# A change to a kernel

A Trainium2 kernel in raw Bass. Each change is traced through the code before it is run; then its result is given, and at the end why.

## The inputs

From the reference program:

~~~python
D_MODEL = 1024
BATCH = 1
SEQ = 256
DEPTH = 2
N_HEADS = 8
N_KV_HEADS = 2
HEAD_DIM = 64
ATTN_WIDTH = N_HEADS * HEAD_DIM
KV_WIDTH = N_KV_HEADS * HEAD_DIM
WINDOW = 128
ROT_DIM = HEAD_DIM // 4
ROPE_THETA = 500000.0
HGRN_HEADS = 4
HGRN_HEAD_DIM = 128
HGRN_WIDTH = HGRN_HEADS * HGRN_HEAD_DIM
CHUNK = 64
NORM_EPS = 1e-6
MASK_VALUE = -1e30
SPLITS = (ATTN_WIDTH, KV_WIDTH, KV_WIDTH, ATTN_WIDTH,
          HGRN_WIDTH, HGRN_WIDTH, HGRN_WIDTH, HGRN_WIDTH,
          D_MODEL, D_MODEL)
IN_WIDTH = 2 * ATTN_WIDTH + 2 * KV_WIDTH + 4 * HGRN_WIDTH + 2 * D_MODEL
DEPTH_2 = 1
N_ATT_HEADS = 8
ATT_WIDTH = N_ATT_HEADS * HEAD_DIM
Q_BLOCK = 128
CONV_WIDTH = 512
CONV_K = 3
N_GROUPS = 4
EXPERTS_PER_GROUP = 4
N_EXPERTS = N_GROUPS * EXPERTS_PER_GROUP
TOP_K_IN_GROUP = 2
D_EXPERT = 256
PLE_DIM = 256
EPS = 1e-6
NEG_INF = -1e30
PROJ_SIZES = (ATT_WIDTH, ATT_WIDTH, ATT_WIDTH, N_ATT_HEADS,
              CONV_WIDTH, CONV_WIDTH, CONV_WIDTH, D_MODEL, D_MODEL)
def setup_inputs(seed=0):
    out = dict(first_inputs(seed))
    for name, value in second_inputs(seed + 1).items():
        if name != "x":
            out[name + "_2"] = value
    return out
def setup_inputs(seed=0):
    import zlib
    import numpy as np
    out = dict(_drawn_inputs(seed))
    spreads = {}
    factors = {'attn_sinks': 8.0,
     'lb_logits': 6.515,
     'q_norm_g_2': 3.968,
     'k_norm_g_2': 4.785,
     'b_rg_2': 3.176,
     'b_re_2': 21.435,
     'ple_norm_g_2': 6.364}
    for name, (base, spread) in spreads.items():
        noise = np.random.default_rng([zlib.crc32(name.encode()), seed]).standard_normal(out[name].shape)
        drawn = base * np.exp(spread * noise) if base else spread * noise
        out[name] = __import__('jax').numpy.asarray(drawn.astype(out[name].dtype))
    for name, factor in factors.items():
        out[name] = (out[name] * factor).astype(out[name].dtype)
    return out
~~~

## The kernel

This version passes the check below. Parts that the changes do not touch are left out, as marked.

~~~python
from contextlib import ExitStack
import numpy as np
import concourse.bass as bass
from concourse import mybir
F32 = mybir.dt.float32
F32R = mybir.dt.float32r
I32 = mybir.dt.int32
U8 = mybir.dt.uint8
ALU = mybir.AluOpType
ACT = mybir.ActivationFunctionType
AX = mybir.AxisListType.X
P = 128
TT = 2
D = 1024
HEAD = 64
KT = D // P
W = 512
RING = 3
# ... lines 19 to 32 left out
NT1 = len(B1_TILES)
# ... lines 34 to 42 left out
T2 = 2 * NT1
TM = T2 + NT2
# ... lines 45 to 74 left out
        self.first = first
        n = len(names)
        self.per = [(n + (p == first)) // 2 for p in range(2)]
    def turn(self, name, layer=0):
        i = self.names.index(name)
        pair = (self.first + i) % 2
        return pair, layer * self.per[pair] + self.base[pair] + i // 2 + 1
# ... lines 82 to 90 left out
AUX1 = Turns(JOBS1, [0, 1], 1)
AUX2 = Turns(JOBS2, [AUX1.base[p] + 2 * AUX1.per[p] for p in range(2)], 1)
# ... lines 93 to 105 left out
def build(nc, A, out):
    ctx = ExitStack()
    with ctx:
# ... lines 109 to 129 left out
        a_tok = sb("a_tok", [P, TT, W])
        v_sb = sb("v_sb", [P, TT, P])
        vh = sb("vh", [P, TT, W])
        qTh = sb("qTh", [P, 1024])
# ... lines 134 to 153 left out
        gain = sb("gain", [P, KT])
# ... lines 155 to 218 left out
        k2 = kTh
# ... lines 220 to 248 left out
        by_size, minus_at, order, before = part(582, 4), part(586, 4), part(590, 4), part(594, 4)
# ... lines 250 to 255 left out
        mm = [ctx.enter_context(nc.psum_tensor(f"mm{i}", [P, 1024], F32)) for i in range(2)]
        aux = [ctx.enter_context(nc.psum_tensor(f"aux{i}", [P, 1024], F32)) for i in range(2)]
        raw_loaded = [sem(f"raw_loaded{i}") for i in range(RING + 1)]
        hi_split, lo_split, tile_done = sem("hi_split"), sem("lo_split"), sem("tile_done")
# ... lines 260 to 267 left out
        names = ("ident_ready", "iota_ready", "amask_ready", "cols_ready", "setup_pe", "lb_in", "lb_exp",
# ... lines 269 to 277 left out
                 "ffn_gain_in", "iota_done", "consts_ready", "ghot_ready", "rank_ready", "order_ready", "at_ready", "order_chain", "pick_ready", "slot_diag_ready",
                 "weights_ready", "slots_ready", "slots_taken", "gather_ready", "ple_done", "ple_taken",
                 "sil_ready", "hid_ready", "eT_ready", "eT_hi_ready", "eT_lo_ready", "y_hi_ready", "y_lo_ready",
                 "scatter_ready", "tail_T_ready", "pg_half",
                 "pg_ready", "final_ready", "out_done", "selneg_ready", "tri_ready", "setup_chain", "angle_chain", "level_seen", "load_begun", "first_loaded0", "first_loaded1", "first_loaded2", "first_loaded3", "quarter_hi", "quarter_lo", "half_loaded", "half_hi", "half_lo",
                 "dve_chain", "act_chain", "pool_chain")
        S = {n: sem(n) for n in names}
        block = ctx.enter_context(nc.Block())
        def tile_width(tile):
# ... lines 287 to 296 left out
        def load_rows(engine, some, loaded):
            for name, src in some:
                a = COL_AT[name]
                dst = colrows[a:a + COL_COUNT[name], :]
                if src.shape[1] < P:
                    dst = dst.rearrange("r (two c) -> r two c", two=2)
                    src = src.unsqueeze(1).broadcast_to([1, 2, HEAD])
                engine.dma_start(dst, src).then_inc(loaded, 16)
# ... lines 305 to 310 left out
        def _(sp):
            def load(t, halves, sofar):
# ... lines 313 to 319 stand in the diff
                    sp.dma_start(dst, src).then_inc(raw_loaded[slot(t)], 16)
                sp.dma_start(*second).then_inc(raw_loaded[slot(t)], 16)
            def halves(t, tile, layer=None):
                matrix, k0, nk, col, width = tile
                w = A[matrix] if layer is None else A[matrix][layer]
                src = w[k0 * P:(k0 + nk) * P, col:col + width].rearrange("(k p) n -> p k n", p=P)
                dst = raws[slot(t)][:, 0:nk * width].rearrange("p (k n) -> p k n", n=width)
                return [(dst[:, 0:nk // 2], src[:, 0:nk // 2]), (dst[:, nk // 2:nk], src[:, nk // 2:nk])]
            def load_late(t, halves_):
                if slot_before(t) is not None:
                    sp.wait_ge(lo_split, RING + slot_before(t) + 1)
                else:
                    sp.wait_ge(S["router_ready"], 1)
                for dst, src in halves_:
                    sp.dma_start(dst, src).then_inc(raw_loaded[slot(t)], 16)
            def expert_halves(t, e, part):
                if part == "down":
                    src = A["w_down_2"][e].rearrange("(p k) n -> p (k n)", k=2)
# ... lines 338 to 349 left out
            for h in range(2):
                sp.dma_start(f_bias[64 * h:64 * h + 8, :], A["b_f_2"].unsqueeze(1)).then_inc(S["f_bias_in"], 16)
            for a, n, src in ((8, 4, A["b_rg_2"]), (12, 16, A["b_re_2"])):
                sp.dma_start(bias[:, a:a + n], src.partition_broadcast(P)).then_inc(in_small, 16)
            sp.dma_start(wf[:], A["w_in_2"][:, 1536:1544].rearrange("(k p) n -> p k n", p=P)).then_inc(in_small, 16)
            sp.dma_start(wr[:, :, 0:4], A["w_rg_2"].rearrange("(k p) n -> p k n", p=P)).then_inc(in_small, 16)
            sp.dma_start(wr[:, :, 4:20], A["w_re_2"].rearrange("(k p) n -> p k n", p=P)).then_inc(in_small, 16)
            for i in range(NT2):
                load(T2 + i, halves(T2 + i, B2_TILES[i]), T2 + i)
                if i == 0:
                    sp.wait_ge(hT_lo_ready, 4 * KT)
                    sp.dma_start(fw, A["final_norm_w"].partition_broadcast(P)).then_inc(in_fw, 16)
                if i == 1:
                    sp.wait_ge(S["b_ready"], 2)
                    sp.dma_start(p_tok, A["p_2"].rearrange("(t p) n -> p t n", p=P)).then_inc(in_p, 16)
            src = A["w_ple_2"].rearrange("(k p) n -> p k n", p=P)
            dst = raws[slot(TM)].rearrange("p (k n) -> p k n", n=D)
            load_late(TM, [(dst[:, k], src[:, k]) for k in range(2)])
            sp.wait_ge(S["order_ready"], 1)
            first = []
            for key in EXPERT_TILES:
# ... lines 371 to 376 left out
                if t == TM + 1:
                    sp.wait_ge(lo_split, RING + slot_before(t) + 1)
                    for k in range(4):
                        for dst, src in pieces:
                            c = slice(k * 256, (k + 1) * 256)
                            sp.dma_start(dst[:, c], src[:, c]).then_inc(S["first_loaded%d" % k], 16)
                    sp.sem_inc(raw_loaded[slot(t)], 32)
# ... lines 384 to 387 left out
            for c in range(2):
                for tt in range(TT):
                    sp.wait_ge(S["final_ready"], 2 * c + tt + 1)
                    sp.dma_start(out[tt * P:(tt + 1) * P, c * W:(c + 1) * W], x[:, tt, c * W:(c + 1) * W]
                                 ).then_inc(S["out_done"], 16)
            sp.wait_ge(S["out_done"], 64)
        @block.gpsimd
        def _(pool):
            angle_count = [0]
            def step(ins):
                angle_count[0] += 1
                ins.then_inc(S["angle_chain"], 1)
                pool.wait_ge(S["angle_chain"], angle_count[0])
# ... lines 401 to 456 left out
            pool.affine_select(out=sel3, in_=sel3, compare_op=ALU.not_equal, fill=-1.0, base=-64,
                               pattern=[[-1, 8], [0, P]], channel_multiplier=1).then_inc(S["selneg_ready"], 1)
            pool.affine_select(out=tri[:, 0:P], in_=tri[:, 0:P], compare_op=ALU.is_ge, fill=0.0, base=0,
                               pattern=[[1, P]], channel_multiplier=-1).then_inc(S["tri_ready"], 1)
# ... lines 461 to 473 left out
        def _(pe):
# ... lines 475 to 486 left out
            def use_tile(t, sofar, body, n, width=2048, first_half=None):
                if first_half is None:
                    pe.wait_ge(lo_split, sofar + (RING + 1))
                body(tile_parts(t, n, width)).then_inc(tile_done, 1)
# ... lines 491 to 495 left out
            def first_products(dst, w, acts, acts_wait, first_half):
                pe.wait_ge(S["half_hi"], first_half)
# ... lines 498 to 504 left out
                pe.wait_ge(S["half_lo"], first_half)
# ... lines 506 to 509 left out
            def group_T(tiles, first, sofar, acts, turn, acts_wait=None, between=None, mid=None, first_half=None):
                pair, value = turn
                pe.wait_ge(mm_free[pair], value)
                for j in range(len(tiles)):
                    def body(parts):
                        for k in range(4):
                            if first_half is not None and j == 0 and k == 2:
# ... lines 517 to 522 stand in the diff
                                continue
                            if acts_wait is not None:
                                acts_wait(j * 4 + k)
                            for c in range(4):
                                last = products_T(mm[pair][:, c * 256:(c + 1) * 256], parts, k, c,
# ... lines 528 to 534 stand in the diff
                pair, value = turn
                banks, free = (aux, aux_free) if in_aux else (mm, mm_free)
                n_tiles = len(tiles)
                for j, tile in enumerate(tiles):
                    nk, n = tile[2], tile[4]
                    if j == 0:
# ... lines 541 to 550 stand in the diff
                                lhs_wait(j * 4 + k)
                            for tt in range(TT):
                                last = products(banks[pair][:, tt * W:tt * W + n], lhs, j * 4 + k, tt,
# ... lines 554 to 560 stand in the diff
                pair, value = turn
                pe.wait_ge(aux_free[pair], value)
# ... lines 563 to 574 left out
            def spread_r(turn, n):
                pe.wait_ge(S["diag_ready"], n)
                ps = begin(turn)
                for tt in range(TT):
                    last = pe.matmul(ps[:, tt * P:(tt + 1) * P], ones[:], diag[:, tt, :], start=True, stop=True)
                end(turn, last)
# ... lines 581 to 624 left out
            with pe.Fori(0, 2) as L:
                def job(name):
                    return AUX1.turn(name, L)
                def level(j):
                    name = f"L{j}"
                    pe.wait_ge(S["W_ready"], level_count(j, L))
                    ps = begin(job(name))
                    e = E[j % 2 == 0] if j != "pair" else None
                    if j == 8:
                        for h in range(4):
                            last = pe.matmul(ps[:, h * P:(h + 1) * P], e[:, h * 256:h * 256 + P],
                                             e[:, h * 256 + P:h * 256 + 256], start=True, stop=True)
                    else:
                        a, b = (fT, logf) if j == "pair" else (e, e)
                        for i in range(8):
                            last = pe.matmul(ps[:, i * P:(i + 1) * P], a[:, i * P:(i + 1) * P], b[:, i * P:(i + 1) * P],
                                             start=True, stop=True)
                    end(job(name), last)
# ... lines 643 to 671 left out
                def b_transposes():
                    pe.wait_ge(S["b_ready"], L + 1)
                    transposes(job("BT"), [b_tok[:, tt * W + c * P:tt * W + (c + 1) * P] for c in range(4) for tt in range(TT)])
                def a_transposes():
                    pe.wait_ge(S["a_ready"], L + 1)
                    transposes(job("AT"), [a_tok[:, tt, c * P:(c + 1) * P] for c in range(4) for tt in range(TT)])
                def col_transposes():
# ... lines 679 to 685 stand in the diff
                         14: [lambda: pvs(0), lambda: scores(2)],
                         15: [lambda: p_transposes(job("P1"), 1, L), lambda: level(7)],
                         16: [lambda: pvs(1), lambda: level(8)],
                         17: [lambda: p_transposes(job("P2"), 2, L), hgrn_out],
                         18: [lambda: pvs(2)], 19: [b_transposes], 20: [a_transposes],
                         28: [lambda: x_transposes(job("N0"), 0, L * 2 + 3)]}
                def between_from(first):
                    def between(j):
                        for f in after.get(first + j, ()):
# ... lines 695 to 697 left out
                for i, name in enumerate(GROUPS1[:11]):
                    form = group_T if name in ("fh", "qh", "ga0", "ga1", "gb0", "gb1") else group
# ... lines 700 to 706 stand in the diff
                for i, name in enumerate(("a0", "a1", "b0", "b1")):
# ... lines 708 to 711 left out
                    group_T(B1_TILES[t:t + 1], t, L * NT1 + t, aT if i < 2 else bT, MM1.turn(name, L))
                    t += 1
                for i, name in enumerate(("o0", "o1")):
                    group(B1_TILES[t:t + 2], t, L * NT1 + t, hT, AUX1.turn("O0", L) if i == 0 else MM1.turn(name, L),
                          hT_part(L * 2 + 1) if i == 0 else None, between_from(t), in_aux=i == 0)
                    if i == 0:
                        pe.sem_inc(aux_ready[AUX1.turn("O0")[0]], 1)
                    t += 2
            def job(name):
                return AUX2.turn(name)
# ... lines 722 to 735 left out
            def scores2(u):
                if u == 0:
# ... lines 738 to 740 left out
                    pe.wait_ge(S["selneg_ready"], 1)
# ... lines 742 to 754 left out
            after = {1: [forget_logits], 3: [lambda: spread_r(job("RB"), 3)], 4: [q2_transposes],
# ... lines 756 to 761 left out
            def between_from(first):
                def between(j):
                    for f in after.get(first + j, ()):
# ... lines 765 to 767 left out
            for i, name in enumerate(GROUPS2[:10]):
# ... lines 769 to 775 stand in the diff
                    pe.wait_ge(S["bT_lo_ready"], 3)
                if i == 2:
                    pe.wait_ge(S["aT_lo_ready"], 3)
                group_T(B2_TILES[t:t + 1], T2 + t, T2 + t, bT if i < 2 else aT, MM2.turn(name), between=between_from(t))
                t += 1
            for i, name in enumerate(("o0", "o1")):
                group(B2_TILES[t:t + 2], T2 + t, T2 + t, hT, MM2.turn(name), hT_part(5) if i == 0 else None,
# ... lines 783 to 813 left out
            pe.wait_ge(lo_split, TM + RING + 1)
# ... lines 815 to 846 left out
            def up(s, part):
                t = AT_TILE["up%d" % part, s]
                if s > 0:
                    pe.wait_ge(lo_split, t + RING + 1)
# ... lines 851 to 856 left out
                for k in range(4):
                    if s == 0:
                        pe.wait_ge(hT_lo_ready, 6 * KT + 4 * part + k + 1)
                        if k < 3:
                            pe.wait_ge(S["quarter_lo"], 3 * part + k + 1)
                        else:
                            pe.wait_ge(lo_split, t + RING + 1)
# ... lines 864 to 882 left out
            def down(s):
                t = AT_TILE["down", s]
                pe.wait_ge(lo_split, t + RING + 1)
# ... lines 886 to 925 left out
            for c in range(2):
                bank = aux[0] if c == 0 else mm[0]
                for j in range(2):
                    t = TG + 2 * c + j
                    def body(parts):
# ... lines 931 to 947 left out
        def _(act):
# ... lines 949 to 961 left out
            def hi(t, width, sofar, loads):
                act.wait_ge(raw_loaded[slot(t)], loads)
                act.wait_ge(tile_done, sofar + 1)
                act.activation(w_hi[:, slot(t), 0:width], raw[:, slot(t), 0:width], ACT.Copy).then_inc(hi_split, 1)
            def hi_in_halves(t, sofar, loads, n):
                act.wait_ge(S["half_loaded"], n * 16 + 16)
                act.wait_ge(tile_done, sofar + 1)
                act.activation(w_hi[:, slot(t), 0:1024], raw[:, slot(t), 0:1024], ACT.Copy).then_inc(S["half_hi"], 1)
                act.wait_ge(raw_loaded[slot(t)], loads)
                act.activation(w_hi[:, slot(t), 1024:2048], raw[:, slot(t), 1024:2048], ACT.Copy).then_inc(hi_split, 1)
            def squares(h, halves):
                if halves is not None:
# ... lines 974 to 985 left out
            def split_T(turn, h, gains, use):
                pair, value = turn
                act.wait_ge(aux_ready[pair], value)
                for k in range(4):
                    act.activation(hT_hi[:, 4 * h + k, :], aux[pair][:, k * 256:(k + 1) * 256], ACT.Copy,
                                   scale=gains[:, 4 * h + k:4 * h + k + 1]).then_inc(hT_hi_ready, 1)
            def exps(u, n, n_heads):
                act.wait_ge(S["S_ready"], n * 3 + (u + 1))
                w = 1024 // n_heads
                for i in range(n_heads):
                    src = s_ring[:, u % 2, i * w:(i + 1) * w]
# ... lines 997 to 1006 left out
            act.wait_ge(S["gain_now"], 1)
# ... lines 1008 to 1025 stand in the diff
                    act.activation(hst[:, 0:8], hst[:, 8:16], ACT.Exp).then_inc(S["lb_exp"], 1)
                squares(1, L * 2 + 2)
                root()
                def sigmoids():
                    act.wait_ge(S["layer_cols"], L + 1)
# ... lines 1031 to 1036 stand in the diff
                                             bias=lcols[:, h:h + 1])
                    ins.then_inc(S["log_ready"], 1)
                def mm_out(name, dst, event, func=ACT.Copy):
                    pair, value = MM1.turn(name, L)
                    act.wait_ge(S["r_ready"], L + 1)
                    act.wait_ge(tile_done, L * NT1 + (LAST1[name] + RING + 1))
# ... lines 1043 to 1045 left out
                def qh_silu():
                    act.wait_ge(S["qh_scaled"], L + 1)
                    act.activation(qTh[:], qTh[:], ACT.Silu).then_inc(S["qTh_ready"], 1)
# ... lines 1049 to 1051 left out
                def pair_exp():
# ... lines 1053 to 1066 left out
                def q_out():
                    pair, value = MM1.turn("q", L)
                    act.wait_ge(tile_done, L * NT1 + (LAST1["q"] + RING + 1))
# ... lines 1070 to 1092 left out
                def a_split():
                    pair, value = AUX1.turn("AT", L)
                    act.wait_ge(aux_ready[pair], value)
                    act.activation(aT_hi[:, :, :].rearrange("p a b -> p (a b)"), aux[pair][:, :], ACT.Copy
                                   ).then_inc(S["aT_hi_ready"], 1)
# ... lines 1098 to 1104 stand in the diff
                    10: [q_out, lambda: level_exp(5)],
# ... lines 1106 to 1120 left out
                    29: [lambda: act.wait_ge(S["gain_now"], L + 2), lambda: split_T(AUX1.turn("N0", L), 0, gain, L * 2 + 2),
                         lambda: squares(0, L * 2 + 3)],
                }
                for i in range(1, NT1):
                    layer_hi(i + 2)
                    if i == 6:
                        with act.If(L < 1):
                            act.wait_ge(S["rope_in"], 1)
                            act.activation(rope[:, :, :, :].rearrange("p a b c -> p (a b c)"),
                                           rope_t[:, 4:6, :, :].rearrange("p a b c -> p (a b c)"), ACT.Sin
# ... lines 1131 to 1136 stand in the diff
                hi(t, 2048, t, 32 * (t // RING + 1))
# ... lines 1138 to 1144 stand in the diff
            def second_root():
# ... lines 1146 to 1163 left out
            def head_norm(i, name):
                pair, value = MM2.turn(name)
                act.wait_ge(tile_done, LAST2[name] + RING + 1)
                act.wait_ge(S["r_ready"], 4)
                for tt in range(TT):
                    ins = act.activation(E[0][:, tt * W:(tt + 1) * W], mm[pair][:, tt * W:(tt + 1) * W], ACT.Square,
                                         scale=r[:, tt:tt + 1])
                ins.then_inc(S["qsq_ready"], 1)
                act.wait_ge(S["qss_ready"], i + 1)
                act.activation(st[:, 24:40], st[:, 8:24], ACT.Sqrt, bias=one[:, 0:1], scale=1.0 / 64
                               ).then_inc(S["qstd_ready"], 1)
# ... lines 1175 to 1234 left out
            for c in range(2):
                if c == 0:
                    act.wait_ge(S["ple_done"], 1)
                else:
                    act.wait_ge(tile_done, TM + RING + 1)
# ... lines 1240 to 1246 left out
            def high_quarter(t, k):
                ins = act.activation(quarter(his[slot(t)], k), quarter(raws[slot(t)], k), ACT.Copy)
                ins.then_inc(S["quarter_hi"] if k < 3 else hi_split, 1)
            for h in range(2):
                if h == 1:
                    act.wait_ge(tile_done, RING + slot_before(TM + 1) + 1)
# ... lines 1253 to 1259 left out
            act.wait_ge(raw_loaded[slot(TM + 2)], 32 * loads_of(TM + 2))
            act.wait_ge(tile_done, RING + slot_before(TM + 2) + 1)
# ... lines 1262 to 1266 left out
            def silu(s):
                act.wait_ge(tile_done, RING + AT_TILE["up1", s] + 1)
                for w in WINDOWS[s % 4]:
                    src = aux[0][:, w * W:w * W + 256] if s % 4 == 0 else aux[s % 2][:, 0:256]
# ... lines 1271 to 1277 left out
            def eT_high(s):
                act.wait_ge(S["eT_ready"], s + 1)
                dst, src = eT_part(bT_hi if s % 2 else aT_hi, s)
                act.activation(dst, src, ACT.Copy).then_inc(S["eT_hi_ready"], 1)
# ... lines 1282 to 1298 left out
            for h in range(2):
                squares(h, 9 + h)
                act.wait_ge(S["tail_T_ready"], h + 1)
                src = aux[1] if h == 0 else mm[1]
# ... lines 1303 to 1308 left out
            for c in range(2):
                for tt in range(TT):
# ... lines 1311 to 1314 left out
                    act.activation(pg[:, tt, c * W:(c + 1) * W], (aux[0] if c == 0 else mm[0])[:, tt * W:(tt + 1) * W],
                                   ACT.Sigmoid, scale=r[:, tt:tt + 1]).then_inc(S["pg_ready"], 1)
        @block.vector
        def _(dve):
# ... lines 1319 to 1337 left out
            def hold(ins):
                setup_count[0] += 1
                ins.then_inc(S["setup_chain"], 1)
                dve.wait_ge(S["setup_chain"], setup_count[0])
# ... lines 1342 to 1355 left out
            dve.sem_inc(lo_split, RING)
            def low(t, width, sofar):
# ... lines 1358 to 1367 stand in the diff
            link(dve.memset(one[:, 0:1], EPS))
# ... lines 1369 to 1387 left out
            def take_rB(turn):
                pair, value = turn
                dve.wait_ge(aux_ready[pair], value)
                ins = dve.tensor_copy(rB[:], aux[pair][:, 0:TT * P])
                release(ins, aux_free[pair], value)
# ... lines 1393 to 1400 left out
            def rest_T(turn, h, gains, use):
                pair, value = turn
                dve.wait_ge(aux_ready[pair], value)
                for k in range(4):
                    kk = 4 * h + k
                    if k % 2 == 0:
                        dve.wait_ge(hT_hi_ready, use * KT + (kk + 2))
                    dve.scalar_tensor_tensor(out=hT_lo[:, kk, :], in0=aux[pair][:, k * 256:(k + 1) * 256],
                                             scalar=gains[:, kk:kk + 1], in1=hT_hi[:, kk, :].bitcast(F32),
                                             op0=ALU.mult, op1=ALU.subtract).then_inc(hT_lo_ready, 1)
                dve.wait_ge(hT_lo_ready, use * KT + (4 * h + 4))
                dve.sem_inc(aux_free[pair], 1)
# ... lines 1413 to 1417 left out
            def softmax_in(u, n, turn, sinks):
# ... lines 1419 to 1425 left out
                src = aux[pair][:, :].rearrange("p (h k) -> p h k", h=nh)
# ... lines 1427 to 1470 left out
            def add_x(turn, done, c, banks=mm, free=mm_free):
                pair, value = turn
                dve.wait_ge(tile_done, done)
                cs = slice(c * W, (c + 1) * W)
# ... lines 1475 to 1485 stand in the diff
                dve.sem_inc(S["cols_ready"], 1)
# ... lines 1487 to 1514 left out
            dve.sem_clear(S["dve_chain"])
# ... lines 1516 to 1526 stand in the diff
                compute_r(L)
# ... lines 1528 to 1533 left out
                def by_feature_out(name, dst, event=None):
                    scaled(dst, MM1.turn(name, L), L * NT1 + (LAST1[name] + RING + 1), event)
                def f_clamp():
                    take_rB(AUX1.turn("RB", L))
# ... lines 1538 to 1549 stand in the diff
                        ins = dve.tensor_tensor_scan(pre[:, c], segment[:], logf[:, c], 0.0, ALU.mult, ALU.add)
                    link(ins)
                def pair_diffs():
# ... lines 1553 to 1557 left out
                def pair_factors():
# ... lines 1559 to 1561 left out
                    tt_(logf, logf, qTh[:, :], ALU.mult).then_inc(S["W_ready"], 1)
# ... lines 1563 to 1586 left out
                def level_factors(j):
# ... lines 1588 to 1593 left out
                    tt_(half(e, 1), half(e, 1), half(qTh[:, :], 1), ALU.mult).then_inc(S["W_ready"], 1)
                def take_level(j):
                    pair, value = AUX1.turn(f"L{j}", L)
                    dve.wait_ge(aux_ready[pair], value)
                    dve.sem_inc(S["level_seen"], 1)
# ... lines 1599 to 1615 left out
                def k_rope():
                    pair, value = MM1.turn("kv", L)
                    dve.wait_ge(tile_done, L * NT1 + (LAST1["kv"] + RING + 1))
# ... lines 1619 to 1659 left out
                def unit_in(u):
                    softmax_in(u, L, AUX1.turn(f"S{u}", L), sinks)
                def unit_out(u):
                    softmax_out(u, L, AUX1.turn(f"V{u}", L), sinks, z)
                def next_gain():
                    link(dve.tensor_copy(gain[:].unsqueeze(1), gains_all[:, bass.ds(L + 1, 1), :]))
                    dve.sem_inc(S["gain_now"], 1)
# ... lines 1667 to 1673 stand in the diff
                    9: [lambda: take_level(3), lambda: level_factors(4)],
# ... lines 1675 to 1678 left out
                    16: [lambda: take_level(7), lambda: level_factors(8),
                         lambda: by_feature_out("ga0", by_feature(ga, 0), S["gate_in"])],
# ... lines 1681 to 1694 left out
                for i in range(1, NT1 + 1):
                    for f in steps.get(i, ()):
                        f()
                    if i < NT1:
                        layer_low(i + 2)
# ... lines 1700 to 1708 stand in the diff
            low(T2 + 2, 2048, T2 + 2)
# ... lines 1710 to 1715 left out
            def second_r():
# ... lines 1717 to 1721 left out
            def by_feature_out(name, dst, event=None):
                scaled(dst, MM2.turn(name), LAST2[name] + RING + 1, event)
            def forget_gate():
# ... lines 1725 to 1732 left out
            def forget_sums():
# ... lines 1734 to 1737 left out
            def head_norm(i, name, dst):
                pair, value = MM2.turn(name)
                dve.wait_ge(S["qsq_ready"], i + 1)
                link(dve.tensor_reduce(st[:, 8:24], E[0].rearrange("p (a b) -> p a b", b=64), AX, ALU.add))
                dve.sem_inc(S["qss_ready"], 1)
                dve.wait_ge(S["qstd_ready"], i + 1)
                link(dve.reciprocal(st[:, 40:56], st[:, 24:40]))
                for tt in range(TT):
                    c = slice(40 + 8 * tt, 48 + 8 * tt)
                    ins = ts_(st[:, c], st[:, c], r[:, tt:tt + 1], ALU.mult)
                link(ins)
                for tt in range(TT):
                    for a in range(2):
                        c = tt * W + a * 256
                        ins = tt_(dst[:, tt * W:(tt + 1) * W].rearrange("p (j g d) -> p g j d", g=2, d=64)[:, a],
                                  mm[pair][:, c:c + 256].rearrange("p (j d) -> p j d", d=64),
                                  st[:, 40 + 8 * tt + 4 * a:44 + 8 * tt + 4 * a].unsqueeze(2).broadcast_to([P, 4, 64]), ALU.mult)
                release(ins, mm_free[pair], value, S["q2_ready"])
# ... lines 1756 to 1791 left out
            def unit_in(u):
                softmax_in(u, 2, AUX2.turn(f"S{u}"), None)
            def unit_out(u):
                softmax_out(u, 2, AUX2.turn(f"V{u}"), None, None)
# ... lines 1796 to 1803 stand in the diff
                14: [lambda: unit_out(2), lambda: by_feature_out("ga0", by_feature(ga, 0), S["gate_in"])],
                16: [lambda: by_feature_out("ga1", by_feature(ga, 1), S["gate_in"]),
                     lambda: a_rest(aT_lo[:, :, :], aT_hi[:, :, :], "AT", 1024, 3, S["aT_lo_ready"])],
                18: [lambda: by_feature_out("gb0", by_feature(gb, 0), S["gate_in"])],
                20: [lambda: by_feature_out("gb1", by_feature(gb, 1), S["gate_in"])],
# ... lines 1809 to 1840 left out
            steps[25] = [constants]
# ... lines 1842 to 1848 stand in the diff
                tt_(los[slot(t)], raws[slot(t)], his[slot(t)].bitcast(F32), ALU.subtract).then_inc(lo_split, 1)
# ... lines 1850 to 1939 left out
            def low_quarter(t, k):
                if k < 3:
                    dve.wait_ge(S["quarter_hi"], 3 * (t - TM - 1) + k + 1)
                else:
                    dve.wait_ge(hi_split, t + RING + 1)
                tt_(quarter(los[slot(t)], k), quarter(raws[slot(t)], k), quarter(his[slot(t)], k).bitcast(F32), ALU.subtract
                    ).then_inc(S["quarter_lo"] if k < 3 else lo_split, 1)
# ... lines 1947 to 1962 left out
            def hidden(s):
                dve.wait_ge(S["sil_ready"], s + 1)
                for w in WINDOWS[s % 4]:
                    src = aux[0][:, w * W + 256:(w + 1) * W] if s % 4 == 0 else aux[s % 2][:, 256:W]
# ... lines 1967 to 1977 left out
            def eT_rest(s):
                dve.wait_ge(S["eT_hi_ready"], s + 1)
                lo_, hi_ = (bT_lo, bT_hi) if s % 2 else (aT_lo, aT_hi)
                dst, src = eT_part(lo_, s)
                tt_(dst, src, eT_part(hi_, s)[0].bitcast(F32), ALU.subtract).then_inc(S["eT_lo_ready"], 1)
# ... lines 1983 to 2006 left out
            for h in range(2):
                dve.wait_ge(S["tail_T_ready"], h + 1)
                src = aux[1] if h == 0 else mm[1]
# ... lines 2010 to 2017 left out
            for c in range(2):
                for tt in range(TT):
                    dve.wait_ge(S["pg_ready"], 2 * c + tt + 1)
                    cs = slice(c * W, (c + 1) * W)
                    link(tt_(pg[:, tt, cs], pg[:, tt, cs], pl[:, tt, cs], ALU.mult))
                    tt_(x[:, tt, cs], x[:, tt, cs], pg[:, tt, cs], ALU.add).then_inc(S["final_ready"], 1)
# ... lines 2024 to 2041 left out
~~~

## The check

Each version is built for the chip and then run in the instruction-level simulator with its race detector on. The run must end, and the outputs must be finite and agree with the reference within bounds. A version can fail by a data race, a semaphore race, a deadlock, NaN or inf, wrong values, a read of memory that it has not written, or a refusal by the build. The simulator fills memory that was never written with NaN and refuses most reads of bytes that still belong to an earlier tile.

## Change 1, to the kernel above

~~~diff
--- before.py
+++ after.py
@@ -313,7 +313,7 @@
                 sp.wait_ge(lo_split, sofar + 1)
                 sp.sem_inc(S["load_begun"], 1)
                 (dst, src), second = halves
-                if t % NT1 == 0:
+                if t % NT1 in (0, 1):
                     sp.dma_start(dst, src).then_inc(S["half_loaded"], 16)
                     sp.sem_inc(raw_loaded[slot(t)], 16)
                 else:
@@ -517,6 +517,10 @@
                                 pe.wait_ge(lo_split, sofar + (RING + 1))
                             if mid is not None and j == 0 and k == 2:
                                 mid()
+                            if first_half is not None and j == 1 and k == 0:
+                                pe.wait_ge(S["half_lo"], first_half + 1)
+                            if first_half is not None and j == 1 and k == 2:
+                                pe.wait_ge(lo_split, sofar + (RING + 2))
                             if first_half is not None and j == 0 and k < 2:
                                 if k == 0:
                                     first_products(mm[pair], parts, acts, acts_wait, first_half)
@@ -528,7 +532,7 @@
                                                   [a[:, j * 4:j * 4 + 4] for a in acts],
                                                   j == 0 and k == 0 and c % 2 == 0, j == len(tiles) - 1 and k == 3)
                         return last
-                    use_tile(first + j, sofar + j, body, W, first_half=first_half if j == 0 else None)
+                    use_tile(first + j, sofar + j, body, W, first_half=first_half)
                     if between is not None:
                         between(j)
             def group(tiles, first, sofar, lhs, turn, lhs_wait=None, between=None, mid=None, in_aux=False, first_half=None):
@@ -541,10 +545,10 @@
                         pe.wait_ge(free[pair], value)
                     def body(parts):
                         for k in range(nk):
-                            if first_half is not None and j == 0 and k == 0:
-                                pe.wait_ge(S["half_lo"], first_half)
-                            if first_half is not None and j == 0 and k == 2:
-                                pe.wait_ge(lo_split, sofar + (RING + 1))
+                            if first_half is not None and k == 0:
+                                pe.wait_ge(S["half_lo"], first_half + j)
+                            if first_half is not None and k == 2:
+                                pe.wait_ge(lo_split, sofar + (RING + 1 + j))
                             if mid is not None and j == 0 and k == 2:
                                 mid()
                             if lhs_wait is not None:
@@ -554,7 +558,7 @@
                                                 [q[:, k, :] for q in parts], j == 0 and k == 0,
                                                 j == n_tiles - 1 and k == nk - 1)
                         return last
-                    use_tile(first + j, sofar + j, body, n, nk * n, first_half if j == 0 else None)
+                    use_tile(first + j, sofar + j, body, n, nk * n, first_half)
                     if between is not None:
                         between(j)
             def begin(turn):
@@ -679,7 +683,7 @@
                     with pe.If(L < 1):
                         pe.wait_ge(in_rows, 16 * 9)
                         pe.transpose(mm[1][:, W:W + N_COLS], colrows, ident[0:N_COLS, 0:N_COLS]).then_inc(S["setup_pe"], 1)
-                after = {0: [col_transposes], 1: [lambda: spread_r(job("RB"), L + 1)], 5: [lambda: level("pair")], 7: [lambda: level(2)], 8: [lambda: level(3)],
+                after = {0: [col_transposes], 1: [lambda: spread_r(job("RB"), L + 1)], 6: [lambda: level("pair")], 7: [lambda: level(2)], 8: [lambda: level(3)],
                          9: [lambda: level(4)], 10: [q_transposes, k_transposes],
                          11: [lambda: scores(0), lambda: level(5)], 12: [lambda: scores(1)],
                          13: [lambda: p_transposes(job("P0"), 0, L), lambda: level(6)],
@@ -700,7 +704,7 @@
                     form(B1_TILES[t:t + 2], t, L * NT1 + t, hT, MM1.turn(name, L),
                          hT_part(L * 2) if i == 0 else None, between_from(t),
                          (lambda: x_transposes(job("N1"), 1, L * 2 + 2)) if i == 0 else None,
-                         first_half=L + 1 if i == 0 else None)
+                         first_half=L * 2 + 1 if i == 0 else None)
                     if i == 0:
                         pe.wait_ge(S["cols_ready"], 1)
                     t += 2
@@ -769,7 +773,7 @@
                 form = group if name in ("q", "k", "v") else group_T
                 form(B2_TILES[t:t + 2], T2 + t, T2 + t, hT, MM2.turn(name), hT_part(4) if i == 0 else None,
                      between_from(t), (lambda: x_transposes(job("N1"), 1, 6)) if i == 0 else None,
-                     first_half=3 if i == 0 else None)
+                     first_half=5 if i == 0 else None)
                 t += 2
             for i, name in enumerate(("b0", "b1", "a0", "a1")):
                 if i == 0:
@@ -1008,18 +1012,18 @@
             split_T((1, 1), 0, gain, 0)
             hi_in_halves(0, 0, 32, 0)
             squares(0, None)
-            hi(1, 2048, 1, 32)
+            hi_in_halves(1, 1, 32, 1)
+            split_T(AUX1.turn("N1"), 1, gain, 0)
             act.sem_clear(S["act_chain"])
             with act.Fori(0, 2) as L:
                 def per(i):
                     return L * (32 * NT1 // RING) + 32 * (i // RING + 1)
                 def layer_hi(i):
-                    if i == NT1:
-                        hi_in_halves(i, L * NT1 + i, per(i), L + 1)
+                    if i >= NT1:
+                        hi_in_halves(i, L * NT1 + i, per(i), L * 2 + (i - NT1 + 2))
                     else:
                         hi(i, tile_width(B1_TILES[i]) if i < NT1 else 2048, L * NT1 + i, per(i))
                 chain[0] = 0
-                split_T(AUX1.turn("N1", L), 1, gain, L * 2)
                 layer_hi(2)
                 with act.If(L < 1):
                     act.wait_ge(S["lb_in"], 1)
@@ -1031,6 +1035,7 @@
                     act.wait_ge(S["fT_ready"], L + 1)
                     link(act.activation(E[0], fT, ACT.Sigmoid))
                     act.activation(kTh[:], fT, ACT.Sigmoid, scale=-1.0).then_inc(S["sig_ready"], 1)
+                def logarithms():
                     for h in range(4):
                         c = slice(h * 256, (h + 1) * 256)
                         ins = act.activation(logf[:, c], E[0][:, c], ACT.Ln, scale=lcols[:, 4 + h:5 + h],
@@ -1098,7 +1103,7 @@
                 def T_out(dst, name, width, event, **kw):
                     copy_out(dst, AUX1.turn(name, L), width, event, **kw)
                 steps = {
-                    2: [sigmoids], 4: [pair_exp, qh_silu],
+                    2: [sigmoids], 3: [logarithms], 4: [pair_exp, qh_silu],
                     6: [lambda: level_exp(2), lambda: mm_out("vh", vh, S["vh_ready"])],
                     7: [lambda: level_exp(3)],
                     8: [kv_out, lambda: level_exp(4)],
@@ -1131,6 +1136,7 @@
                                            ).then_inc(S["rope_sin"], 1)
                     for f in steps.get(i, ()):
                         f()
+                split_T(AUX1.turn("N1", L + 1), 1, gain, L * 2 + 2)
                 act.sem_clear(S["act_chain"])
             chain[0] = 0
             def hi2(t):
@@ -1138,7 +1144,6 @@
             act.wait_ge(in_small, 16 * 5)
             act.wait_ge(S["wf_zero"], 1)
             act.activation(by_half(wf_hi), wf_twice, ACT.Copy).then_inc(S["wf_hi_ready"], 1)
-            split_T(AUX2.turn("N1"), 1, gain, 4)
             hi2(T2 + 2)
             squares(1, 6)
             root()
@@ -1358,10 +1363,11 @@
                 dve.wait_ge(hi_split, sofar + RING + 1)
                 tt_(w_lo[:, slot(t), 0:width], raw[:, slot(t), 0:width], w_hi[:, slot(t), 0:width].bitcast(F32), ALU.subtract
                     ).then_inc(lo_split, 1)
-            def low_in_halves(t, sofar, n):
+            def low_first_half(t, n):
                 dve.wait_ge(S["half_hi"], n + 1)
                 tt_(w_lo[:, slot(t), 0:1024], raw[:, slot(t), 0:1024], w_hi[:, slot(t), 0:1024].bitcast(F32), ALU.subtract
                     ).then_inc(S["half_lo"], 1)
+            def low_second_half(t, sofar):
                 dve.wait_ge(hi_split, sofar + RING + 1)
                 tt_(w_lo[:, slot(t), 1024:2048], raw[:, slot(t), 1024:2048], w_hi[:, slot(t), 1024:2048].bitcast(F32), ALU.subtract
                     ).then_inc(lo_split, 1)
@@ -1475,11 +1481,14 @@
                 ins = tt_(x[:, :, cs], x[:, :, cs], banks[pair][:, :].rearrange("p (t n) -> p t n", t=TT), ALU.add)
                 release(ins, free[pair], value)
             rest_T((1, 1), 0, gain, 0)
-            low_in_halves(0, 0, 0)
+            low_first_half(0, 0)
+            low_second_half(0, 0)
             for h in range(2):
                 dve.wait_ge(in_x[h], 16)
                 dve.sem_inc(x_ready, 1)
-            low(1, 2048, 1)
+            low_first_half(1, 1)
+            rest_T(AUX1.turn("N1"), 1, gain, 0)
+            low_second_half(1, 1)
             def take_cols():
                 dve.wait_ge(S["setup_pe"], 2)
                 hold(dve.tensor_copy(cols[:], mm[1][:, W:W + N_COLS]))
@@ -1516,11 +1525,11 @@
             with dve.Fori(0, 2) as L:
                 chain[0] = 0
                 def layer_low(i):
-                    if i == NT1:
-                        low_in_halves(i, L * NT1 + i, L + 1)
+                    if i >= NT1:
+                        low_first_half(i, L * 2 + (i - NT1 + 2))
+                        low_second_half(i, L * NT1 + i)
                     else:
                         low(i, tile_width(B1_TILES[i]) if i < NT1 else 2048, L * NT1 + i)
-                rest_T(AUX1.turn("N1", L), 1, gain, L * 2)
                 with dve.If(L < 1):
                     take_cols()
                 layer_low(2)
@@ -1538,12 +1547,13 @@
                     by_feature_out("fh", fT)
                     link(ts_(fT, fT, GATE_FLOOR, ALU.max))
                     dve.sem_inc(S["fT_ready"], 1)
-                def scan():
+                def key_gate():
                     dve.wait_ge(S["sig_ready"], L + 1)
                     for h in range(4):
                         c = slice(h * 256, (h + 1) * 256)
                         ins = ts_(kTh[:, c], kTh[:, c], lcols[:, 4 + h:5 + h], ALU.mult)
                     ins.then_inc(S["kTh_ready"], 1)
+                def scan():
                     dve.wait_ge(S["log_ready"], L + 1)
                     for h in range(4):
                         c = slice(h * 256, (h + 1) * 256)
@@ -1667,7 +1677,7 @@
                 def merged(name, gate, c, other=None):
                     merge(MM1.turn(name, L), L * NT1 + (LAST1[name] + RING + 1), gate, c, other, L * 2 + 1)
                 steps = {
-                    2: [f_clamp], 3: [scan, pair_diffs], 4: [lambda: by_feature_out("qh", qTh[:], S["qh_scaled"])],
+                    2: [f_clamp], 3: [key_gate], 4: [scan, pair_diffs, lambda: by_feature_out("qh", qTh[:], S["qh_scaled"])],
                     5: [pair_factors, lambda: level_diffs(2)],
                     6: [lambda: take_level("pair"), lambda: level_factors(2), lambda: level_diffs(3)],
                     8: [lambda: take_level(2), lambda: level_factors(3), k_rope, lambda: level_diffs(4)],
@@ -1700,9 +1710,9 @@
                     if i == 9:
                         with dve.If(L < 1):
                             later_gains()
+                rest_T(AUX1.turn("N1", L + 1), 1, gain, L * 2 + 2)
                 dve.sem_clear(S["dve_chain"])
             chain[0] = 0
-            rest_T(AUX2.turn("N1"), 1, gain, 4)
             dve.wait_ge(S["wf_hi_ready"], 1)
             tt_(by_half(wf_lo), wf_twice, by_half(wf_hi).bitcast(F32), ALU.subtract).then_inc(S["wf_lo_ready"], 1)
             compute_r(2)
@@ -1796,8 +1806,8 @@
             def merged(name, gate, c, other=None):
                 merge(MM2.turn(name), LAST2[name] + RING + 1, gate, c, other, 5)
             steps = {
-                1: [second_r], 2: [lambda: head_norm(0, "q", a_tok[:, :, :].rearrange("p a b -> p (a b)"))],
-                4: [lambda: take_rB(AUX2.turn("RB")), forget_gate, lambda: head_norm(1, "k", k2[:, :])], 5: [forget_sums],
+                1: [lambda: low(T2 + 3, 2048, T2 + 3), second_r], 2: [lambda: head_norm(0, "q", a_tok[:, :, :].rearrange("p a b -> p (a b)"))],
+                4: [lambda: take_rB(AUX2.turn("RB")), forget_gate, lambda: low(T2 + 6, 2048, T2 + 6), lambda: head_norm(1, "k", k2[:, :])], 5: [forget_sums],
                 7: [lambda: unit_in(0)], 8: [lambda: unit_in(1), lambda: by_feature_out("cc", E[1])],
                 10: [lambda: unit_out(0), lambda: unit_in(2), make_u],
                 11: [conv], 12: [lambda: unit_out(1)], 13: [conv_gate],
@@ -1842,7 +1852,7 @@
             for i in range(1, NT2 + 1):
                 for f in steps.get(i, ()):
                     f()
-                if T2 + i + 2 <= TM:
+                if T2 + i + 2 <= TM and i not in (1, 4):
                     low(T2 + i + 2, 2048, T2 + i + 2)
             def split_low(t):
                 dve.wait_ge(hi_split, t + RING + 1)
~~~

### Trace

1. The hunks in order, facts only.
 - SP `load`: tiles with `t % NT1` equal to 0 or 1 now send the first half's DMA to `half_loaded`; `raw_loaded` gets a plain 16.
 - PE `group_T` and `group`: tile j=1 waits `half_lo` at `first_half + 1` and `lo_split` at `RING + 2`.
 - PE `after`: `level("pair")` moves from 5 to 6. `first_half` becomes 2L+1, and 5 in the last part.
 - ACT: tile 1 in halves; `split_T` of N1 moves before the loop and to the end of each trip; `layer_hi` halves for i >= NT1; `logarithms` split from `sigmoids`.
 - DVE: `low_in_halves` cut in two; `rest_T` of N1 moved likewise; `key_gate` cut from `scan`; `low(T2+3)` and `low(T2+6)` moved inside steps 1 and 4.

2. Half counts. Prelude n is 0 (tile 0) and 1 (tile 1). In trip L, i = NT1 gives 2L+2 and i = NT1+1 gives 2L+3. Thus L=0 gives 2, 3 and L=1 gives 4, 5. `half_hi` and `half_lo` reach n+1, so PE needs 1,2 then 3,4 then 5,6. The code asks `L * 2 + 1` and +1, then 5 and 6. These agree.

3. Does `t % NT1 in (0, 1)` catch an unwanted tile? `GROUPS1[:11]` gives 22 tiles, a and b give 4, o gives 4: 30 by the printed loops. The last part has 20 + 4 + 4 = 28, so its largest t is 60 + 27 = 87, below 90. Only tiles 60 and 61 match there, and ACT treats exactly those in halves through the last trip's `layer_hi`. Closed.

4. `raw_loaded` for a halved tile: `sp.sem_inc(..., 16)` plus the second DMA's 16. ACT's wait for `loads`, 32 for tile 1, needs that second DMA complete. The first half is covered by `half_loaded` alone, which must therefore be exact.

5. Is `half_loaded` exact at tile 0? `dve.sem_inc(lo_split, RING)` puts `lo_split` at 3 at once. `load` waits `lo_split >= sofar + 1`: 1 for tile 0, 2 for tile 1. Both pass without any tile having been split. SP issues tile 0's first half (+16 on `half_loaded`), its second half, then tile 1's first half (+16 on `half_loaded`). No printed wait separates the two half DMAs. The SP lines between are partly left out, but the wait in `load` cannot hold tile 1 back.

6. The consumer is `act.wait_ge(S["half_loaded"], n * 16 + 16)`, for n=0 the value 16. With both DMAs in flight, 9 units from tile 0 and 7 from tile 1 meet it. The Trainium skill's DMA page says that a DMA's semaphore counts up to 16 engines finishing independently, and that two DMAs in flight sharing one semaphore can let an earlier wait pass before its data has landed; it asks for one semaphore per in-flight slot. Completion on one issuing engine is not FIFO either. So `w_hi[:, slot(0), 0:1024]` can be made from bytes of `raw` still arriving.

7. Could something else order ACT's read after tile 0's first half? The next wait is `tile_done >= sofar + 1`, which PE supplies and which does not concern the load. `raw_loaded` is waited on only before the second half. Nothing closes it.

8. A middle case: tile 30. Its load waits `lo_split >= 31`, meaning tile 27 is split. Tile 31's load waits for 32, meaning tile 28 is split. Low of 28 depends on hi of 28 and its own load, not on tile 30's DMA. So tile 31's first half may be issued while tile 30's is in flight, and the wait for 48 can be met by both. Tiles 60 and 61 repeat this at 80. Before the change only one halved tile existed per 30, and tile 0's first half was consumed through `half_hi` and `lo_split` long before the next: one DMA at a time on that semaphore.

9. Can the moved N1 work deadlock first? PE runs `mid` at j=0, k=2, after `lo_split` for tile 0. DVE order is `low_second_half(0, 0)`, x_ready, `low_first_half(1, 1)`, `rest_T`. ACT order is halves of 0, squares, halves of 1, `split_T`. Halves of 1 need only the load and the ring; PE then reaches `mid`. `rest_T` waits for `aux_ready` and `hT_hi`, both of which arrive, and PE's k=4 onward follows. It runs through.

10. Trip ends: `split_T(AUX1.turn("N1", L + 1))` waits for PE's next trip, whose tile 0 needs hi and lo of tile NT1, issued at i=28 before. With L=1 the turn is base + 2·per, the same as `AUX2.base`, so it matches provided N1 holds the same place in both job lists, which are not printed. `use` values are 0, 2, 4: `hT_lo_ready` thresholds continue. `gain` was updated before, since ACT already waited `gain_now >= L + 2` at step 29.

11. `take_cols` now follows `low_second_half(1, 1)`. PE's `col_transposes` is queued after tile 0 and PE waits `cols_ready` only after the group, so no cycle appears.

12. The gate chain: ACT step 2 sigmoids, `sig_ready`; DVE step 3 `key_gate`; ACT step 3 `logarithms` gives `log_ready`; DVE step 4 `scan` and `pair_diffs`, before `by_feature_out("qh", ...)`. ACT step 4 runs `pair_exp`, then `qh_silu`. The order is consistent. `pair_factors` at DVE step 5 feeds `level("pair")` after tile 6, and `take_level("pair")` at step 6 needs tile 6's low half, done at step 4. PE's pair still precedes `level(2)` at 7, so turns keep their order.

13. `low(T2 + 3)` and `low(T2 + 6)` run once each, because the loop skips i = 1 and 4. The lows stay in tile order 3, 4, 5, 6, and `lo_split` stays matched.

14. Weighing. The dependencies moved between engines hold on the printed lines. The fault is the shared `half_loaded`: its wait for 16 comes near the start and can be met by increments of two unordered DMAs. Missing ordering of the raw bytes is the consequence, but the first thing met is the semaphore wait itself. The forecast is a semaphore race at `half_loaded`; the remaining doubt is whether the checker accepts DMAs of one queue as ordered.

Verdict before the run: it fails with a semaphore race (chance of passing: 22 in 100).

### Result

The version failed with a semaphore race.

~~~text
SemaphoreRace: Activation (I-5228) waits for semaphore $236 half_loaded >= 16, which can be met by SP (I-88) (incremented it to 16) and also by SP (I-108) (incremented it to 32): on hardware the wait may pass after either.
~~~

## Trying a fix

Steps 5 and 6 found this: Activation's wait for half_loaded >= 16 can be met by SP's I-88 (to 16) or I-108 (to 32), the first halves of tiles 0 and 1. Step 8 repeats it at tiles 30/31 and 60/61. Each tile of a pair needs its own semaphore.

~~~diff
--- before.py
+++ after.py
@@ -280,5 +280,5 @@
                  "sil_ready", "hid_ready", "eT_ready", "eT_hi_ready", "eT_lo_ready", "y_hi_ready", "y_lo_ready",
                  "scatter_ready", "tail_T_ready", "pg_half",
-                 "pg_ready", "final_ready", "out_done", "selneg_ready", "tri_ready", "setup_chain", "angle_chain", "level_seen", "load_begun", "first_loaded0", "first_loaded1", "first_loaded2", "first_loaded3", "quarter_hi", "quarter_lo", "half_loaded", "half_hi", "half_lo",
+                 "pg_ready", "final_ready", "out_done", "selneg_ready", "tri_ready", "setup_chain", "angle_chain", "level_seen", "load_begun", "first_loaded0", "first_loaded1", "first_loaded2", "first_loaded3", "quarter_hi", "quarter_lo", "half_loaded0", "half_loaded1", "half_hi", "half_lo",
                  "dve_chain", "act_chain", "pool_chain")
         S = {n: sem(n) for n in names}
@@ -315,5 +315,5 @@
                 (dst, src), second = halves
                 if t % NT1 in (0, 1):
-                    sp.dma_start(dst, src).then_inc(S["half_loaded"], 16)
+                    sp.dma_start(dst, src).then_inc(S["half_loaded%d" % (t % NT1)], 16)
                     sp.sem_inc(raw_loaded[slot(t)], 16)
                 else:
@@ -969,5 +969,5 @@
                 act.activation(w_hi[:, slot(t), 0:width], raw[:, slot(t), 0:width], ACT.Copy).then_inc(hi_split, 1)
             def hi_in_halves(t, sofar, loads, n):
-                act.wait_ge(S["half_loaded"], n * 16 + 16)
+                act.wait_ge(S["half_loaded%d" % (t % NT1)], n * 16 + 16)
                 act.wait_ge(tile_done, sofar + 1)
                 act.activation(w_hi[:, slot(t), 0:1024], raw[:, slot(t), 0:1024], ACT.Copy).then_inc(S["half_hi"], 1)
@@ -1013,5 +1013,5 @@
             hi_in_halves(0, 0, 32, 0)
             squares(0, None)
-            hi_in_halves(1, 1, 32, 1)
+            hi_in_halves(1, 1, 32, 0)
             split_T(AUX1.turn("N1"), 1, gain, 0)
             act.sem_clear(S["act_chain"])
@@ -1021,5 +1021,5 @@
                 def layer_hi(i):
                     if i >= NT1:
-                        hi_in_halves(i, L * NT1 + i, per(i), L * 2 + (i - NT1 + 2))
+                        hi_in_halves(i, L * NT1 + i, per(i), L + 1)
                     else:
                         hi(i, tile_width(B1_TILES[i]) if i < NT1 else 2048, L * NT1 + i, per(i))
~~~

half_loaded0 serves tiles 0, 30, 60 and half_loaded1 serves 1, 31, 61, each waited at 16, 32, 48. The next load on either needs lo_split from tiles split after the earlier wait, so only one DMA is in flight per semaphore. half_hi and half_lo keep their counts up to 6. One more semaphore is needed; $236 leaves likely room. The remaining risk is a hidden fault in the moved N1 or gate work. Chance of passing: 82 in 100.

The patched version passed the check.

The pass confirms that separate counts for tiles 0 and 1 of each part clear the reported race; the patched version was not run on a chip. The patch cures the fault and adds no order: both first-half loads may still be in flight, and the change's halved loads and moved work stay. It uses one more semaphore. The waits for tiles 30, 31, 60 and 61 passed with it but were not tested alone.

## Why change 1 failed

The rule, from the Trainium skill's DMA page: two DMAs in flight that share one semaphore can together fill a wait meant for the first, so each in-flight slot needs its own. Where a wait is meant for the first of two DMAs that share one semaphore, the second's increment is safe only when it is ordered after the wait, or after the increments that the wait counted; tile 1's was neither.

Before the change one tile in NT1 = 30 used `half_loaded`. Tile 30's load waits `lo_split >= 31`, so tile 0's half was consumed long before. A chip could be harmed too: by the page, ACT could copy `raw` bytes not yet landed (not run).

The trace in hindsight. Steps 5 and 6 decided it: `lo_split` starts at 3 against gates of 1 and 2, and partial increments of both DMAs can add up to 16. The half indices 0 to 5, NT1 = 30, last tile 87, and the waits of 48 and 80 in step 8 hold. The doubt in step 14, whether DMAs of one queue count as ordered, is settled for this wait: nothing is ordered across engines, and the checker reported the race. The patched version keeps the moved N1 work, the gate chain and the PE waits, so the conclusions of steps 9 to 13 stand in the simulator; step 10 rested on job lists left out. The later pairs of step 8 were not reported, and no run tested them apart.

To carry over. When a change lets a second tile use a DMA completion semaphore, check whether its DMA can be issued before the first tile's wait has passed, counting any head start given to the ring's gate; if so, and the first wait counts only the first DMA's increments, give each DMA its own semaphore or order the second DMA after that wait or after those increments. A wait that counts the full increments of both, as `raw_loaded` at 32 does for a whole tile loaded in two parts, may share one.
